# A change to a kernel

A Trainium2 kernel in raw Bass. Each change is traced through the code before it is run; then its result is given, and at the end why.

## The inputs

From the reference program:

~~~python
D_MODEL = 1024
BATCH = 1
SEQ = 256
DEPTH = 1
N_HEADS_DIL = 6
N_HEADS_MOBA = 6
N_HEADS_MEM = 4
N_HEADS_MIX = N_HEADS_DIL + N_HEADS_MOBA + N_HEADS_MEM
HEAD_DIM = D_MODEL // N_HEADS_MIX
W_DIL = N_HEADS_DIL * HEAD_DIM
W_MOBA = N_HEADS_MOBA * HEAD_DIM
W_MEM = N_HEADS_MEM * HEAD_DIM
MIX_WIDTH = W_DIL + W_MOBA + W_MEM
IN_WIDTH = 3 * W_DIL + 3 * W_MOBA + W_MEM
DIL_CONFIGS = ((128, 1), (512, 4), (2048, 16))
BAND_BLOCK = 128
MOBA_BLOCK = 256
MOBA_TOPK = 3
MOBA_QBLOCK = 128
MEM_LEN = 256
PEER_HEADS = 8
PEER_NKEYS = 128
PEER_EXPERTS = PEER_NKEYS * PEER_NKEYS
PEER_TOPK = 16
PEER_DKEY = 256
PEER_CHUNK = 128
RMS_EPS = 1e-6
NEG_INF = -1e30
DEPTH_2 = 2
CHUNK = 64
Q_BLOCK = 128
EPS = 1e-6
HEAD_DIM_2 = 64
FOX_HEADS = 8
FOX_W = FOX_HEADS * HEAD_DIM_2
SB_HEADS = 8
SB_W = SB_HEADS * HEAD_DIM_2
MLA_HEADS = 8
MLA_Q_RANK = 384
MLA_KV_RANK = 256
MLA_NOPE = 64
MLA_ROPE = 32
MLA_V = 64
MLA_W = MLA_HEADS * MLA_V
ROPE_BASE = 10000.0
N_BRANCH = 3
def setup_inputs(seed=0):
    out = dict(first_inputs(seed))
    for name, value in second_inputs(seed + 1).items():
        if name != "x":
            out[name + "_2"] = value
    return out
def setup_inputs(seed=0):
    import zlib
    import numpy as np
    out = dict(_drawn_inputs(seed))
    spreads = {}
    factors = {'qg_dil': 4.753,
     'kg_dil': 4.646,
     'qg_moba': 3.911,
     'kg_moba': 4.167,
     'qg_mem': 4.331,
     'kg_mem': 3.908,
     'g_memtok': 3.229,
     'og_dil': 3.725,
     'og_moba': 3.534,
     'og_mem': 4.26,
     'g_ffn': 2.944,
     'g_mix_2': 2.832,
     'b_ada_2': 5.403,
     'g_mla_q_2': 8.0,
     'w_mla_uq_2': 2.874,
     'g_mla_kv_2': 8.0}
    for name, (base, spread) in spreads.items():
        noise = np.random.default_rng([zlib.crc32(name.encode()), seed]).standard_normal(out[name].shape)
        drawn = base * np.exp(spread * noise) if base else spread * noise
        out[name] = jnp.asarray(drawn.astype(out[name].dtype))
    for name, factor in factors.items():
        out[name] = (out[name] * factor).astype(out[name].dtype)
    return out
~~~

## The kernel

This version passes the check below. Parts that the changes do not touch are left out, as marked.

~~~python
import math
from contextlib import ExitStack
import numpy as np
import concourse.bass as bass
from concourse import mybir
F32 = mybir.dt.float32
F32R = mybir.dt.float32r
U32 = mybir.dt.uint32
I32 = mybir.dt.int32
ALU = mybir.AluOpType
ACT = mybir.ActivationFunctionType
AX_X = mybir.AxisListType.X
P = 128
D = 1024
DC = D // P
S = 256
# ... lines 17 to 19 left out
SCALE = 1.0 / math.sqrt(HD)
MLA_SCALE = 96 ** -0.5
NLAYER = 2
FT = 22
NKEY = 128
LOWEST = -3.0e38
RING = 6
# ... lines 27 to 33 stand in the diff
S_V = S_MEM + MEM_K
S_MEM_V = S_V + W_IN_V // 2
S_VM = S_MEM_V + MEM_V
S_OUT1 = S_VM + W_IN_V // 2
# ... lines 38 to 44 stand in the diff
LAYER_ROWS = [r + j for r, n in ((R_QL, 3), (R_KVL, 2), (R_F, 1), (R_KR, 2), (R_FQK, 8), (R_FV, 4),
                                 (R_SQK, L_SLOTS - R_SQK)) for j in range(n)]
# ... lines 47 to 49 left out
assert S_LAYER % RING == 0 and L_SLOTS % RING == 0
# ... lines 51 to 53 left out
assert len(FIRST_ROWS) == S_OUT1
T_QK, T_MEM, T_V, T_MEM_V, T_VM, T_PQ, T_KEYS, T_LAYER = (
# ... lines 56 to 62 stand in the diff
    return 32 if h // 2 == L_F else 512
LT_QL, LT_KVL, LT_F, LT_KR, LT_FQK, LT_FV, LT_SQK, LT_SV, LT_UQ, LT_UK, LT_UV, LT_GATE, L_TILES = (
    int(x) for x in np.cumsum([0, 3, 2, 1, 2, 8, 2, 8, 2, 8, 4, 2, 24]))
assert L_TILES % 2 == 0
W_MIX, W_FFN, L_WIDE = 0, 1, 2
# ... lines 68 to 81 left out
C_ONES, C_BONES, C_IDENT, C_TRI, C_CAUS, C_CHNK, C_SB01, C_SBNEG, C_IOTA, C_IOTA16, C_INV, C_KEEP = (
# ... lines 83 to 131 left out
def build(nc, stream, consts, early, vecs, x_in, mem_in, keys_in, pos_in, cond_in, sel_in, ada_in, out):
    with ExitStack() as ctx:
        def sb(name, shape, dt=F32):
            return ctx.enter_context(nc.sbuf_tensor(name, shape, dt))
        def sem(name):
            return ctx.enter_context(nc.semaphore(name))
        ring = sb("ring", [P, RING, 1024])
        xT = sb("xT", [P, DC, S])
        uT_at = nc.sbuf_base
        uT = sb("uT", [P, DC, S])
        cst = sb("cst", [P, C_KEEP])
# ... lines 143 to 150 left out
        u_hi = nc.alloc_sbuf_tensor_at("u_hi", [P, DC, S], F32R, offset=sq_at)
        u_lo = nc.alloc_sbuf_tensor_at("u_lo", [P, DC, S], F32R, offset=uT_at)
        part_hi = sb("part_hi", [P, 4, 512], F32R)
        lo_at = nc.sbuf_base
        part_lo = sb("part_lo", [P, 4, 512], F32R)
# ... lines 156 to 178 left out
        cut = Cut()
# ... lines 180 to 185 left out
        bias = cut(12, 384)
# ... lines 187 to 191 left out
        oT = cut(8, S)
        ada_early = cut(8, D)
        cut = Cut()
        cut.at = AHEAD * S
        qry_at = cut.at
        qry = cut(16, S)
        keysT = cut(16, 128)
        query_end = cut.at
        cut.at = qry_at
# ... lines 201 to 204 left out
        cut.at = query_end
# ... lines 206 to 218 left out
        G = arena[:, :].rearrange("p (i t) -> p i t", i=NKEY)
# ... lines 220 to 224 left out
        cut = Cut()
        cut.at = shared_end
# ... lines 227 to 256 left out
        assert cut.at <= NKEY * S
# ... lines 258 to 262 left out
        f_hi = nc.alloc_sbuf_tensor_at("f_hi", [P, DC, FW], F32R, offset=arena_at + 4 * gates_at)
        f_lo = nc.alloc_sbuf_tensor_at("f_lo", [P, DC, FW], F32R, offset=arena_at + 4 * (gates_at + DC * FW))
# ... lines 265 to 271 stand in the diff
        EXP_AT, TURN_AT, LAST_LOWS = AHEAD - 9, AHEAD - 3, 6
        bank = [ctx.enter_context(nc.psum_tensor(f"bank{i}", [P, 512], F32)) for i in range(8)]
        ONES = cst[:, C_ONES:C_ONES + P]
        BONES = cst[:, C_BONES:C_BONES + P]
        IDENT = cst[:, C_IDENT:C_IDENT + P]
        TRI = cst[:, C_TRI:C_TRI + P]
        loaded = [sem(f"slot{i}_loaded") for i in range(RING)]
# ... lines 279 to 286 left out
        pos_loaded = sem("pos_loaded")
        keys_loaded = sem("keys_loaded")
# ... lines 289 to 305 left out
        p_normed = sem("mixed_normed_chunk_ready")
# ... lines 307 to 310 left out
        tile_full = sem("tile_full")
        tile_out = sem("tile_evicted")
# ... lines 313 to 333 left out
        pg_out = sem("pick_grid_evicted")
        ada_loaded = [sem(f"ada_late{i}_loaded") for i in range(6)]
# ... lines 336 to 342 stand in the diff
        rows_set = sem("forget_rows_of_ones_set")
        cum_moved = sem("forget_sums_moved")
# ... lines 345 to 351 left out
        turn_ready = sem("angles_ready")
# ... lines 353 to 395 left out
        def _(sp):
            for k in range(4):
                sp.dma_start(xT[:, 2 * k:2 * k + 2, :], x_in[:, 2 * k:2 * k + 2, :]).then_inc(x_loaded[k], 16)
            for s in range(2):
                sp.dma_start(ring[:, s, :], stream[s]).then_inc(loaded[s], 16)
            sp.dma_start(memT, mem_in).then_inc(mem_loaded, 16)
            for s in range(2, RING):
                sp.dma_start(ring[:, s, :], stream[s]).then_inc(loaded[s], 16)
            sp.dma_start(erl, early).then_inc(early_loaded, 16)
            sp.dma_start(cst[:, 512:C_KEEP], consts[:, 512:C_KEEP]).then_inc(cst_loaded, 16)
            sp.dma_start(cond[:, :], cond_in).then_inc(cond_loaded, 16)
            sp.dma_start(pos_i[:, :], pos_in).then_inc(pos_loaded, 16)
            nfirst = (S_PEER // RING) - 1
            for n in range(RING, 5 * RING):
                sp.wait_ge(slot_begun, n + 2 - RING)
                row = FIRST_ROWS[n] if n < S_OUT1 else n
                sp.dma_start(ring[:, n % RING, :], stream[row]).then_inc(loaded[n % RING], 16)
            with sp.Fori(5, 1 + nfirst) as it:
                for s in range(RING):
                    sp.wait_ge(slot_begun, it * RING + (s + 2 - RING))
                    sp.dma_start(ring[:, s, :], stream[it * RING + s]).then_inc(loaded[s], 16)
            sp.wait_ge(mix_taken, M_OUT1)
            sp.dma_start(keysT, keys_in).then_inc(keys_loaded, 16)
            def refill(it, s, row):
                sp.wait_ge(slot_begun, it * RING + (s + 2 - RING))
                sp.dma_start(ring[:, s, :], stream[row]).then_inc(loaded[s], 16)
# ... lines 422 to 445 left out
            with sp.Fori(0, NLAYER) as l:
                for n in range(L_SLOTS):
                    sp.wait_ge(slot_begun, l * L_SLOTS + (S_LAYER + n + 2 - RING))
                    sp.dma_start(ring[:, n % RING, :], stream[l * L_SLOTS + (S_LAYER + LAYER_ROWS[n])])\
                        .then_inc(loaded[n % RING], 16)
            for pair in range(4):
                sp.wait_ge(fin_ready, pair * 2 + 2)
                sp.dma_start(out[:, pair * 2:pair * 2 + 2, :], uT[:, pair * 2:pair * 2 + 2, :]).then_inc(stored, 16)
            sp.wait_ge(stored, 64)
        @block.tensor
        def _(pe):
            def slot(n, uses=0):
                pe.wait_ge(loaded[n % RING], (uses + (n // RING + 1)) * 16)
                return ring[:, n % RING, :]
            def free_bank(t, more=0):
                if not isinstance(more, int) or t >= 2:
                    pe.wait_ge(tile_out, more + (t - 1))
                return bank[t % 2]
            def linear(n, t, src, kc, uses=0, more=0, width=P, fresh=None):
                w = slot(n, uses)
                b = free_bank(t, more)
                for c in range(kc):
                    if fresh is not None:
                        pe.wait_ge(fresh[0], fresh[1] + (c + 1))
                    m = pe.matmul(b[0:width, 0:S], w[:, c * width:(c + 1) * width], src[:, c, :],
                                  start=c == 0, stop=c == kc - 1)
                    if c == 0:
                        m.then_inc(slot_begun, 1)
                m.then_inc(tile_full, 1)
                return m
# ... lines 476 to 548 left out
            def project_values(kind):
                n, t, src, per, width = pieces[kind]
# ... lines 551 to 553 left out
                if k == 0:
                    pe.wait_ge(tile_out, t)
# ... lines 556 to 562 left out
                if c == DC - 1:
                    m.then_inc(tile_full, 2)
# ... lines 565 to 570 left out
            for a in range(16 + 3):
# ... lines 572 to 585 left out
                if 0 <= a - 3:
                    if a - 3 in (0, 6, 10):
                        pe.wait_ge(tile_out, {0: T_V, 6: T_MEM_V, 10: T_VM}[a - 3] + 2)
# ... lines 589 to 606 left out
            pe.wait_ge(tile_out, T_PQ)
# ... lines 608 to 612 left out
            for j in range(4, 8):
                mix_part(j, PAIR_CHUNK, True, True)
                for c in {4: (), 5: (0, 1), 6: (2, 3), 7: (4, 5)}[j]:
# ... lines 616 to 633 stand in the diff
                    cc = (h % 2) * 4 + c
                    hi = part_hi[:, h % 4, c * width:(c + 1) * width]
                    lo = part_lo[:, h % 4, c * width:(c + 1) * width]
                    o, first, last = outs(cc)
                    if fresh is not None:
                        pe.wait_ge(fresh[0], fresh[1] + (cc + 1))
                    m = pe.matmul(o, hi, u(cc), start=first, stop=False, **flags)
                    if c == 0 and h % 2 == 0:
                        m.then_inc(slot_begun, 1)
                    m = pe.matmul(o, hi, l(cc), start=False, stop=False, **flags)
                    if c == 0:
                        m.then_inc(half_begun, 1)
                    m = pe.matmul(o, lo, u(cc), start=False, stop=last, **flags)
# ... lines 647 to 670 stand in the diff
                expert_act(i, i, 0)
            with pe.Fori(1, AHEAD // 6 - 1) as it:
# ... lines 673 to 714 left out
            for l in range(NLAYER):
                uses, tiles = l * (L_SLOTS // RING), l * L_TILES
                before, wide = l * L_HALVES + PEER_HALVES, l * (L_WIDE * DC)
# ... lines 718 to 722 left out
                def project(n, t, fresh=None, width=P):
# ... lines 724 to 727 left out
                    m.then_inc(tile_full, 1)
                def project_tokens(n, t):
                    pe.wait_ge(tile_out, tiles + (T_LAYER + t))
                    for c in range(DC):
                        h = 2 * n + c
                        pe.wait_ge(lo_ready, before + (h + 1))
                        hi, lo = part_hi[:, h % 4, :], part_lo[:, h % 4, :]
                        for tt in range(2):
# ... lines 736 to 740 left out
                            if tt == 0:
                                m.then_inc(half_begun, 1)
                            m = pe.matmul(o, u_hi[:, c, rows], lo, start=False, stop=c == DC - 1)
                    m.then_inc(tile_full, 2)
# ... lines 745 to 767 left out
                for j in range(8):
# ... lines 769 to 775 left out
                    m.then_inc(tile_full, 1)
                for j in range(4):
# ... lines 778 to 784 left out
                    m.then_inc(tile_full, 1)
# ... lines 786 to 789 left out
                def gate_logits(j):
# ... lines 791 to 794 left out
                    m.then_inc(tile_full, 1)
# ... lines 796 to 880 left out
                before = l * L_HALVES + (PEER_HALVES + LH_FFN)
# ... lines 882 to 888 left out
                def ffn_up(f, k, more, before, fresh=None):
                    if f >= 2:
                        pe.wait_ge(silu_done, more + (f - 1))
                    ffn_in(k, 2 * (f % 2), before, fresh).then_inc(g_full, 1)
                    if f >= 2:
                        pe.wait_ge(h_ready, more + (f - 1))
                    ffn_in(k + 1, 1 + 2 * (f % 2), before).then_inc(up_full, 1)
# ... lines 896 to 919 left out
        def _(act):
            def evict(t, dst, more=0, func=ACT.Copy, scale=1.0, bias=0.0, width=S, rows=P, cols=None):
                act.wait_ge(tile_full, more + (t + 1))
                src = bank[t % 2][0:rows, 0:width]
                return act.activation(dst, src, func, scale=scale, bias=bias).then_inc(tile_out, 1)
            def square(dst, src, scale=D ** -0.5):
                return act.activation(dst, src, ACT.Square, scale=scale)
            def root_of(dst, src, scale=1.0):
                return act.activation(dst, src, ACT.Sqrt, scale=scale, bias=small[:, 0:1])
            act.dma_start(cst[:, 0:512], consts[:, 0:512]).then_inc(ones_loaded, 16)
# ... lines 930 to 938 left out
            act.wait_ge(mem_loaded, 16)
            for c in range(DC):
                m = square(sq[:, c, :], memT[:, c, :])
            m.then_inc(mem_sq, 1)
# ... lines 943 to 949 stand in the diff
                if p >= 1:
                    act.wait_ge(pnorm_ready, p)
                act.activation(root[:, :], bank[6 + p % 2][:, :], ACT.Sqrt, scale=1.0 / HD,
                               bias=small[:, 0:1]).then_inc(proot_ready, 1)
# ... lines 954 to 965 left out
            def exps(a):
# ... lines 967 to 970 left out
                for qt in range(2):
                    lo, hi = (0, w) if qt == 0 else (w, w + 256)
                    m = act.activation(pr_sb[:, a % 3, lo:hi], sc_sb[:, a % 3, lo:hi], ACT.Exp,
                                       bias=small[:, 8 + 2 * (a % 3) + qt:9 + 2 * (a % 3) + qt],
                                       accum_out=small[:, 16 + 2 * (a % 3) + qt:17 + 2 * (a % 3) + qt])
                m.then_inc(exp_done, 1)
            def copy(a):
# ... lines 978 to 981 left out
                act.activation(pt_sb[:, a % 2, 0:w], bank[4][:, 0:w], ACT.Copy).then_inc(pt_copied, 1)
            def square_pair(p):
                act.wait_ge(out_taken, p + 1)
                square(sq[:, p, :], oT[:, PAIR_CHUNK[p], :], 1.0).then_inc(og_sq, 1)
            for a in range(16 + 2):
                if a in (3, 7, 13):
                    t, v, width = {3: (T_V, v_dil, 384), 7: (T_MEM_V, v_mem, 256), 13: (T_VM, v_moba, 384)}[a]
# ... lines 989 to 1007 left out
            root_of(wgt2[:, 0, :], bank[4][:, 0:S], 1.0 / 384).then_inc(og_root, 1)
# ... lines 1009 to 1019 stand in the diff
                    fetch_early(2)
            def gelu(i, more, dst=None):
                act.wait_ge(a_full, more + (i + 1))
                if i >= AHEAD + 2:
# ... lines 1024 to 1040 stand in the diff
                evict(T_KEYS + j, simi[:, j // 4, (j % 4) * 4:(j % 4) * 4 + 4, :].rearrange("p a b -> p (a b)"),
                      width=512)
            act.drain().then_inc(gelu_done, 1)
            def column_distance(q, it):
                if not isinstance(it, int):
                    act.wait_ge(pg_full, it * 4 + (q - 3))
                elif q:
                    act.wait_ge(a_full, AHEAD - 1 if q == 1 else AHEAD)
                for t in (2, 3):
                    act.activation(hot_j[q][:, t, :], cst[:, C_IOTA:C_IOTA + P], ACT.Abs,
                                   bias=pickT[:, 3, bass.ds(it * 16 + q * 4 + t, 1)])
            def last_columns(q):
                last = hot_j[q][:, 2:4, :].rearrange("p a b -> p (a b)")
                act.activation(last, last, ACT.Relu, scale=-1.0, bias=1.0).then_inc(col_last, 1)
            with act.Fori(0, AHEAD // 6 - 2) as it:
                for r in range(6):
                    high_parts(r + 2, it, 6)
                    gelu(r, it * 6, G[:, bass.ds(it * 6 + r, 1), :].rearrange("p a b -> p (a b)"))
            for i in range(AHEAD - 12, AHEAD):
# ... lines 1060 to 1065 left out
                if i == TURN_AT:
# ... lines 1067 to 1069 left out
                    act.activation(pickT[:, 2, :], bank[3][:, 0:S], ACT.Copy).then_inc(turn_out, 1)
# ... lines 1071 to 1081 left out
            def keep_grid(q, it):
                act.wait_ge(pg_scaled, it * 4 + (q + 1))
                act.activation(G[:, AHEAD:NKEY, bass.ds(it * 16 + q * 4, 4)],
                               bank[GRID_BANK[q]][:, :].rearrange("p (t i) -> p i t", t=4)[:, AHEAD:NKEY, :],
                               ACT.Copy).then_inc(pg_out, 1)
# ... lines 1087 to 1094 left out
            def fetch_ada(n, more):
                act.dma_start(ada_late[:, n % 6, :], ada_in[more + (ADA_EARLY + n)]).then_inc(ada_loaded[n % 6], 16)
# ... lines 1097 to 1104 left out
            k0 = 2 * AHEAD
# ... lines 1106 to 1111 left out
            turns = (NLAYER * ADA - ADA_EARLY) // 6
# ... lines 1113 to 1119 left out
            act.wait_ge(ada_used, (turns - 1) * 6 + 1)
# ... lines 1121 to 1134 left out
            def high_chunk(c, at, shift):
                act.wait_ge(u_chunk, at + (c + 1))
                act.activation(u_hi[:, c, :], uT[:, c, :], ACT.Identity, bias=shift).then_inc(uhi_chunk, 1)
            for l in range(NLAYER):
# ... lines 1139 to 1141 left out
                uses, wide = l * (L_SLOTS // RING), l * (L_WIDE * DC)
# ... lines 1143 to 1154 left out
                def ev_heads(t, dst, scale=1.0):
                    act.wait_ge(tile_full, tiles + (T_LAYER + t + 1))
                    for i in range(2):
                        m = act.activation(dst[i], bank[t % 2][i * HD:(i + 1) * HD, 0:S], ACT.Copy, scale=scale)
                    m.then_inc(tile_out, 1)
# ... lines 1160 to 1180 left out
                for k in range(1, L_UQ + 1):
# ... lines 1182 to 1194 left out
                    if k == L_FQK + 4:
# ... lines 1196 to 1199 left out
                        act.activation(fb[0:8, 3, :], fb[0:8, 2, :], ACT.Ln, bias=1.0).then_inc(f_ready, 1)
# ... lines 1201 to 1209 left out
                def unit_exps(u):
                    if UNITS[u][0] == BREAK:
# ... lines 1212 to 1216 left out
                        act.activation(e, e, ACT.Ln, bias=1.0).then_inc(ln_ready, 1)
# ... lines 1218 to 1221 left out
                    for qt, lo, hi in ((0, 0, P), (1, P, 384)):
                        k = 2 * (a % 3) + qt
                        m = act.activation(pr_sb[:, a % 3, lo:hi], sc_sb[:, a % 3, lo:hi], ACT.Exp,
                                           bias=small[:, 8 + k:9 + k], accum_out=small[:, 16 + k:17 + k])
                    m.then_inc(exp_done, 1)
                def unit_copy(u):
# ... lines 1228 to 1232 left out
                    act.activation(pt_sb[:, a % 2, 0:384], bank[4 + u % 2][:, 0:384], ACT.Copy).then_inc(pt_copied, 1)
# ... lines 1234 to 1260 left out
                def merged_high(c):
                    act.wait_ge(merged_ready, l * DC + (c + 1))
                    act.activation(m_hi[:, c, :], merged[:, c, :], ACT.Copy).then_inc(mhi_chunk, 1)
# ... lines 1264 to 1299 left out
                def silu(f, more):
                    act.wait_ge(gate_scaled, more + (f + 1))
                    g = act2[:, f % 2, :]
                    act.activation(g, g, ACT.Silu, bias=small[:, 57 + f % 2:58 + f % 2]).then_inc(silu_done, 1)
                before = l * L_HALVES + (PEER_HALVES + LH_FFN)
                def ffn_high(k, it=0):
                    split_slot(S_LAYER + L_FFN + k, k, uses + it, before + it * 12)
# ... lines 1307 to 1310 left out
                with act.Fori(0, (FT - 2) // 2) as it:
# ... lines 1312 to 1321 left out
        def _(pool):
            def low_half(n, h, before):
# ... lines 1324 to 1333 stand in the diff
                elif q:
                    pool.wait_ge(a_full, AHEAD - 1 if q == 1 else AHEAD)
                for t in (0, 1):
                    at = it * 16 + q * 4 + t
                    m = pool.tensor_scalar(hot_j[q][:, t, :], cst[:, C_IOTA:C_IOTA + P], pickT[:, 1, at:at + 1], None,
# ... lines 1339 to 1348 left out
        def _(v):
# ... lines 1350 to 1366 left out
            for p in range(9):
                if p < 8:
                    v.wait_ge(tile_out, T_QK + 2 * p + 2)
# ... lines 1370 to 1394 left out
            def modulation_early(n):
                if n < 8:
                    v.wait_ge(cond_ready, 1)
                v.wait_ge(ada_early_loaded[n % 8], 16 * (n // 8 + 1))
                w = ada_early[:, n % 8, :]
                v.tensor_tensor_reduce(w, w, cond[:, :], 1.0, 0.0, ALU.mult, ALU.add,
                                       mod[:, 0, n:n + 1]).then_inc(ada_early_used, 1)
            def top(a):
# ... lines 1403 to 1412 left out
                else:
                    for qt, lo, hi in ((0, 0, P), (1, P, 384)):
                        m = v.tensor_tensor_reduce(sc_sb[:, a % 3, lo:hi], b[:, lo:hi], bias[:, at, lo:hi],
                                                   1.0, LOWEST, ALU.add, ALU.max, mx[:, qt:qt + 1])
# ... lines 1417 to 1420 left out
            def normalise(a):
# ... lines 1422 to 1426 left out
                for qt in range(2):
                    lo, hi = (0, w) if qt == 0 else (w, w + 256)
# ... lines 1429 to 1434 stand in the diff
            for a in range(16 + 4):
                if a < 16:
                    top(a)
                if 0 <= a - 1 < 16:
                    normalise(a - 1)
                if a >= 5 and a % 2:
# ... lines 1441 to 1446 stand in the diff
                    normed(oT[:, c, :], oT[:, c, :], vec[:, V_OG + c:V_OG + c + 1], r, og_chunk)
            for g, (r, src, pairs) in enumerate(((rstd[:, 0:S], root[:, 0:S], (0, 1, 2)),
                                                 (rstd[:, S:2 * S], root[:, S:2 * S], (3, 4)),
                                                 (wgt2[:, 1, :], wgt2[:, 0, :], (5, 6, 7)))):
                v.wait_ge(og_root, g + 1)
# ... lines 1452 to 1501 stand in the diff
                v.drain()
# ... lines 1503 to 1514 left out
            for tt in range(2):
                v.wait_ge(tile_out, T_KEYS + 4 * (tt + 1))
# ... lines 1517 to 1519 left out
                v.wait_ge(tile_out, T_KEYS + 8)
# ... lines 1521 to 1559 left out
            def row_hots(q, it):
                if not isinstance(it, int):
# ... lines 1562 to 1564 left out
                for t in range(4):
                    m = v.tensor_scalar(hot_i[q][:, t, :], cst[:, C_IOTA:C_IOTA + P],
                                        pickT[:, 0, bass.ds(it * 16 + q * 4 + t, 1)],
                                        pickT[:, 2, bass.ds(it * 16 + q * 4 + t, 1)], ALU.is_equal, ALU.mult)
                m.then_inc(hot_ready, 1)
            def scale_grid(q, it):
                v.wait_ge(pg_full, it * 4 + (q + 1))
# ... lines 1572 to 1588 stand in the diff
            with v.Fori(1, S // 16) as it:
                for q in range(4):
                    scale_grid(q, it - 1)
                    row_hots(q, it)
# ... lines 1593 to 1603 stand in the diff
                v.tensor_tensor(w_lo[:, i % 2, :], src, w_hi[:, i % 2, :], ALU.subtract).then_inc(w_ready, 1)
            def weigh(i, more, gi):
                v.wait_ge(gelu_done, more + (i + 2))
                v.wait_ge(y_step, more + (i - 1))
                v.tensor_tensor(wgt2[:, i % 2, :], act2[:, i % 2, :], gi, ALU.mult)
                v.drain()
                split_weights(wgt2[:, i % 2, :], i)
            def weigh_ahead(i, it):
                if i >= 2 or not isinstance(it, int):
                    v.wait_ge(y_step, it * 12 + (i - 1))
                split_weights(G[:, bass.ds(it * 12 + i, 1), :].rearrange("p a b -> p (a b)"), i)
            def modulation(r, it):
                v.wait_ge(ada_loaded[r], it * 16 + 16)
                w = ada_late[:, r, :]
                v.tensor_tensor_reduce(w, w, cond[:, :], 1.0, 0.0, ALU.mult, ALU.add,
# ... lines 1619 to 1629 left out
            with v.Fori(1, AHEAD // 12) as it:
                sum_ahead(it)
            v.wait_ge(pg_out, S // 4)
            k0 = 2 * AHEAD
            low_parts(k0, 0)
            low_parts(k0 + 1, 0)
            weigh(AHEAD, 0, G[:, AHEAD, :])
            low_parts(k0 + 2, 0)
            low_parts(k0 + 3, 0)
            weigh(AHEAD + 1, 0, G[:, AHEAD + 1, :])
            turns = (NLAYER * ADA - ADA_EARLY) // 6
            with v.Fori(0, turns) as it:
                for r in range(6):
                    low_parts(k0 + 2 * r + 4, it)
                    modulation(r, it)
# ... lines 1645 to 1655 stand in the diff
                v.drain()
                for k, (col, gv) in enumerate(((8, VL_GMIX), (32, VL_GFFN))):
                    v.scalar_tensor_tensor(gmod[:, l, 8 * k:8 * k + 8], mod[:, l, col:col + 8], 1.0,
                                           vec[:, vl + gv:vl + gv + 8], ALU.add, ALU.mult)
            for c in range(DC):
                if c == 6:
                    v.wait_ge(y_step, NKEY)
                elif c % 2 == 0:
                    v.wait_ge(y_bank, c // 2 + 1)
                v.tensor_tensor(xT[:, c, :], bank[4 + c // 2][:, (c % 2) * S:(c % 2 + 1) * S], xT[:, c, :],
                                ALU.add).then_inc(x_chunk, 1)
            def normed_chunks(w, at, gain, shift):
# ... lines 1668 to 1670 left out
                for c in range(DC + 1):
# ... lines 1672 to 1674 left out
                    if c:
                        v.wait_ge(uhi_chunk, at + c)
                        v.scalar_tensor_tensor(u_lo[:, c - 1, :], uT[:, c - 1, :], shift(c - 1), u_hi[:, c - 1, :],
                                               ALU.add, ALU.subtract).then_inc(ulo_chunk, 1)
            for l in range(NLAYER):
# ... lines 1680 to 1692 left out
                before, wide = l * L_HALVES + PEER_HALVES, l * (L_WIDE * DC)
                def weight_low(h):
                    v.wait_ge(hi_ready, before + (h + 1))
                    w = half_width(h)
                    v.tensor_tensor(part_lo[:, h % 4, 0:w], ring[:, slot_of_half(h) % RING, (h % 2) * w:(h % 2 + 1) * w],
                                    part_hi[:, h % 4, 0:w], ALU.subtract).then_inc(lo_ready, 1)
# ... lines 1699 to 1702 left out
                for k in range(1, L_UQ):
# ... lines 1704 to 1706 left out
                    if k == L_F + 1:
                        v.wait_ge(tile_out, l * L_TILES + T_LAYER + LT_KVL + 2)
# ... lines 1709 to 1726 left out
                    if k == L_FQK + 3:
                        v.wait_ge(rope_ready, 1)
                        v.wait_ge(tile_out, l * L_TILES + T_LAYER + LT_KR + 2)
# ... lines 1730 to 1745 left out
                v.wait_ge(tile_out, l * L_TILES + T_LAYER + LT_UQ + 8)
# ... lines 1747 to 2061 left out
~~~

## The check

Each version is built for the chip and then run in the instruction-level simulator with its race detector on. The run must end, and the outputs must be finite and agree with the reference within bounds. A version can fail by a data race, a semaphore race, a deadlock, NaN or inf, wrong values, a read of memory that it has not written, or a refusal by the build. The simulator fills memory that was never written with NaN and refuses most reads of bytes that still belong to an earlier tile.

## Change 1, to the kernel above

~~~diff
--- before.py
+++ after.py
@@ -27,7 +27,7 @@
 W_IN_QK, W_IN_V, MEM_K, MEM_V, W_OUT1, PEER_Q = 14, 8, 2, 2, 8, 16
 ADA = 48
 PEER_SLOTS = 2 * NKEY
-ADA_EARLY = 24
+ADA_EARLY = 18
 AHEAD = 48
 S_QK = 0
 S_MEM = S_QK + W_IN_QK
@@ -38,7 +38,9 @@
 S_PQ = S_OUT1 + W_OUT1
 S_PEER = S_PQ + PEER_Q
 S_LAYER = S_PEER + PEER_SLOTS
-PEER_HALVES = 2 * PEER_SLOTS
+PQ_PLAIN = 2
+PQ_HALVES = 2 * (PEER_Q - PQ_PLAIN)
+PEER_HALVES = PQ_HALVES + 2 * PEER_SLOTS
 L_QL, L_KVL, L_F, L_KR, L_FQK, L_FV, L_SQK, L_SV, L_UQ, L_UK, L_UV, L_GATE, L_WO, L_OUT, L_FFN, L_SLOTS = (
     int(x) for x in np.cumsum([0, 3, 2, 1, 2, 8, 4, 8, 4, 4, 2, 2, 24, 12, 8, 3 * FT]))
 R_F, R_FQK, R_FV, R_KR, R_QL, R_KVL, R_SQK = (int(x) for x in np.cumsum([0, 1, 8, 4, 2, 3, 2]))
@@ -56,7 +58,7 @@
     int(x) for x in np.cumsum([0, W_IN_QK, 2, 2, 2, 2, PEER_Q, 8]))
 LH_IN, LH_GATE, LH_WO, LH_OUT, LH_FFN, L_HALVES = (
     int(x) for x in np.cumsum([0, 2 * L_UQ, 48, 24, 16, 6 * FT]))
-assert all(h % 4 == 0 for h in (PEER_HALVES, LH_GATE, LH_WO, LH_OUT, LH_FFN, L_HALVES))
+assert all(h % 4 == 0 for h in (PQ_HALVES, PEER_HALVES, LH_GATE, LH_WO, LH_OUT, LH_FFN, L_HALVES))
 def slot_of_half(h):
     return h // 2 if h < LH_GATE else L_GATE + (h - LH_GATE) // 2
 def half_width(h):
@@ -265,7 +267,7 @@
         assert 2 * DC * FW <= 24 * S
         sq_latent = sc_sb[:, 0:2, :].rearrange("p a b -> p (a b)").rearrange("p (a b) -> p a b", b=S)
         sq_kv = sc_sb[:, 2:3, :].rearrange("p a b -> p (a b)").rearrange("p (a b) -> p a b", b=S)
-        tab = oT[:, 0:5, :]
+        tab = bias[:, :, :].rearrange("p a b -> p (a b)")[:, 0:5 * S].rearrange("p (a b) -> p a b", a=5)
         sp_sb = arena[:, fb_at:fb_at + 3 * 384].rearrange("p (a b) -> p a b", a=3)
         pos_i = sb("pos_i", [P, S], I32)
         GRID_BANK = (2, 3, 0, 1)
@@ -336,7 +338,8 @@
         half_begun = sem("half_slot_begun")
         hi_ready = sem("high_parts_ready")
         lo_ready = sem("low_parts_ready")
-        usplit_ready = sem("normed_parts_ready")
+        phi_chunk = sem("mixed_normed_high_chunk_ready")
+        plo_chunk = sem("mixed_normed_low_chunk_ready")
         ada_used = sem("ada_used")
         ada_early_loaded = [sem(f"ada_early{i}_loaded") for i in range(8)]
         ada_early_used = sem("ada_early_used")
@@ -616,18 +619,6 @@
                     mixed_sum(c)
             mixed_sum(6)
             mixed_sum(7)
-            for j in range(PEER_Q):
-                linear(S_PQ + j, T_PQ + j, uT, DC, fresh=(p_normed, 0) if j == 0 else None)
-            pe.wait_ge(keys_loaded, 16)
-            pe.wait_ge(tile_out, T_KEYS)
-            for j in range(8):
-                tt, g0 = j // 4, (j % 4) * 4
-                b = free_bank(T_KEYS + j)
-                for g in range(4):
-                    side, h = (g0 + g) // 8, (g0 + g) % 8
-                    m = pe.matmul(b[:, g * P:(g + 1) * P], qry[:, 2 * h + side, tt * P:(tt + 1) * P],
-                                  keysT[:, g0 + g, :], start=True, stop=True)
-                m.then_inc(tile_full, 1)
             def passes(h, before, outs, u, l, fresh=None, width=P, bank_done=None, **flags):
                 pe.wait_ge(lo_ready, before + (h + 1))
                 for c in range(4):
@@ -647,24 +638,43 @@
                     if bank_done is not None and cc in (1, 3, 5):
                         m.then_inc(bank_done, 1)
                 return m
+            for j in range(PEER_Q):
+                if j < PQ_PLAIN:
+                    linear(S_PQ + j, T_PQ + j, uT, DC, fresh=(p_normed, 0) if j == 0 else None)
+                    continue
+                b = free_bank(T_PQ + j)
+                for h in (2 * (j - PQ_PLAIN), 2 * (j - PQ_PLAIN) + 1):
+                    m = passes(h, 0, lambda c: (b[:, 0:S], c == 0, c == DC - 1),
+                               lambda c: u_hi[:, c, :], lambda c: u_lo[:, c, :],
+                               (plo_chunk, 0) if j == PQ_PLAIN else None)
+                m.then_inc(tile_full, 1)
+            pe.wait_ge(keys_loaded, 16)
+            pe.wait_ge(tile_out, T_KEYS)
+            for j in range(8):
+                tt, g0 = j // 4, (j % 4) * 4
+                b = free_bank(T_KEYS + j)
+                for g in range(4):
+                    side, h = (g0 + g) // 8, (g0 + g) % 8
+                    m = pe.matmul(b[:, g * P:(g + 1) * P], qry[:, 2 * h + side, tt * P:(tt + 1) * P],
+                                  keysT[:, g0 + g, :], start=True, stop=True)
+                m.then_inc(tile_full, 1)
             def expert_act(i, k, turns, slots=12):
                 more = turns * 6
                 if not isinstance(more, int) or i >= 2:
                     pe.wait_ge(gelu_done, more + i)
                 for h in (2 * k, 2 * k + 1):
-                    m = passes(h, turns * (2 * slots), lambda c: (bank[i % 2][:, 0:S], c == 0, c == DC - 1),
+                    m = passes(h, turns * (2 * slots) + PQ_HALVES, lambda c: (bank[i % 2][:, 0:S], c == 0, c == DC - 1),
                                lambda c: u_hi[:, c, :], lambda c: u_lo[:, c, :])
                 m.then_inc(a_full, 1)
             def expert_sum(i, k, turns, experts=6, slots=12):
                 first = i == 0 and isinstance(turns, int)
                 pe.wait_ge(w_ready, turns * experts + (i + 1))
                 for h in (2 * k, 2 * k + 1):
-                    m = passes(h, turns * (2 * slots), lambda c: (bank[4 + c // 2][:, (c % 2) * S:(c % 2 + 1) * S],
+                    m = passes(h, turns * (2 * slots) + PQ_HALVES, lambda c: (bank[4 + c // 2][:, (c % 2) * S:(c % 2 + 1) * S],
                                                                     first and c % 2 == 0, False),
                                lambda c: w_hi[:, i % 2, :], lambda c: w_lo[:, i % 2, :],
                                bank_done=y_bank if i == NKEY - 1 else None, skip_group_check=True)
                 m.then_inc(y_step, 1)
-            pe.wait_ge(usplit_ready, 1)
             for i in range(6):
                 if i < 2:
                     pe.wait_ge(tile_out, T_LAYER - 1 + i)
@@ -943,7 +953,7 @@
             def fetch_early(b):
                 if b:
                     act.wait_ge(ada_early_used, 8 * b)
-                for k in range(8):
+                for k in range(min(8, ADA_EARLY - 8 * b)):
                     act.dma_start(ada_early[:, k, :], ada_in[8 * b + k]).then_inc(ada_early_loaded[k], 16)
             def pair_root(p):
                 act.wait_ge(psum_ready, p + 1)
@@ -1009,11 +1019,35 @@
             for c in range(DC):
                 act.wait_ge(mix_taken, c + 1)
                 square(sq[:, c, :], xT[:, c, :]).then_inc(p_sq, 1)
+            def split_half(n, h, uses, before, width=512):
+                act.wait_ge(loaded[n % RING], (uses + (n // RING + 1)) * 16)
+                if not isinstance(before, int) or before + h >= 4:
+                    act.wait_ge(half_begun, before + (h - 2))
+                act.activation(part_hi[:, h % 4, 0:width], ring[:, n % RING, (h % 2) * width:(h % 2 + 1) * width],
+                               ACT.Copy).then_inc(hi_ready, 1)
+            def split_slot(n, k, uses, before):
+                for h in (2 * k, 2 * k + 1):
+                    split_half(n, h, uses, before)
+            def high_parts(k, turns, slots=12):
+                split_slot(S_PEER + k, k, turns * (slots // RING), turns * (2 * slots) + PQ_HALVES)
+            def query_high(h):
+                split_half(S_PQ + PQ_PLAIN + h // 2, h, 0, 0)
             act.wait_ge(p_sum, 1)
             root_of(root[:, 0:S], bank[0][:, 0:S]).then_inc(p_root, 1)
+            query_high(0)
+            query_high(1)
+            for c in range(DC):
+                act.wait_ge(p_normed, c + 1)
+                act.activation(u_hi[:, c, :], uT[:, c, :], ACT.Copy).then_inc(phi_chunk, 1)
+            query_high(2)
+            query_high(3)
             for j in range(PEER_Q):
+                if 2 <= j < PEER_Q - 2:
+                    query_high(2 * j)
                 evict(T_PQ + j, qry[:, j, :])
-                if j == 8:
+                if 2 <= j < PEER_Q - 2:
+                    query_high(2 * j + 1)
+                if j == 6:
                     act.wait_ge(turn_ready, 1)
                     act.activation(cosT[:, :], tab[:, 0, :], ACT.Sin)
                     act.activation(sinT[:, :], tab[:, 1, :], ACT.Sin).then_inc(rope_ready, 1)
@@ -1024,17 +1058,6 @@
                     act.wait_ge(w_ready, more + (i - 1))
                 act.activation(act2[:, i % 2, :] if dst is None else dst, bank[i % 2][:, 0:S], ACT.Gelu)\
                     .then_inc(gelu_done, 1)
-            def split_half(n, h, uses, before, width=512):
-                act.wait_ge(loaded[n % RING], (uses + (n // RING + 1)) * 16)
-                if not isinstance(before, int) or before + h >= 4:
-                    act.wait_ge(half_begun, before + (h - 2))
-                act.activation(part_hi[:, h % 4, 0:width], ring[:, n % RING, (h % 2) * width:(h % 2 + 1) * width],
-                               ACT.Copy).then_inc(hi_ready, 1)
-            def split_slot(n, k, uses, before):
-                for h in (2 * k, 2 * k + 1):
-                    split_half(n, h, uses, before)
-            def high_parts(k, turns, slots=12):
-                split_slot(S_PEER + k, k, turns * (slots // RING), turns * (2 * slots))
             high_parts(0, 0)
             high_parts(1, 0)
             for j in range(8):
@@ -1324,10 +1347,11 @@
                 pool.wait_ge(hi_ready, before + (h + 1))
                 pool.tensor_tensor(part_lo[:, h % 4, :], ring[:, n % RING, (h % 2) * 512:(h % 2 + 1) * 512],
                                    part_hi[:, h % 4, :], ALU.subtract).then_inc(lo_ready, 1)
+            pool.wait_ge(lo_ready, PQ_HALVES)
             with pool.Fori(0, (AHEAD - LAST_LOWS) // 6) as it:
                 for r in range(6):
                     for h in (2 * r, 2 * r + 1):
-                        low_half(S_PEER + r, h, it * 12)
+                        low_half(S_PEER + r, h, it * 12 + PQ_HALVES)
             def column_hots(q, it):
                 if it:
                     pool.wait_ge(pg_full, it * 4 + (q - 3))
@@ -1429,6 +1453,13 @@
                     pr = pr_sb[:, a % 3, lo:hi]
                     m = v.tensor_scalar(pr, pr, r[:, qt:qt + 1], None, ALU.mult)
                 m.then_inc(prob_ready, 1)
+            def rest_of_half(n, h, before):
+                v.wait_ge(hi_ready, before + (h + 1))
+                v.tensor_tensor(part_lo[:, h % 4, :], ring[:, n % RING, (h % 2) * 512:(h % 2 + 1) * 512],
+                                part_hi[:, h % 4, :], ALU.subtract).then_inc(lo_ready, 1)
+            def rest_of_slot(n, k, before):
+                for h in (2 * k, 2 * k + 1):
+                    rest_of_half(n, h, before)
             def take(p):
                 v.wait_ge(pv_full, 2 * p + 2)
                 v.tensor_copy(oT[:, PAIR_CHUNK[p], :], bank[6 + p % 2][:, 0:S]).then_inc(out_taken, 1)
@@ -1441,6 +1472,13 @@
                     take((a - 5) // 2)
                 if 2 <= a < 10:
                     modulation_early(a - 2)
+            v.wait_ge(pos_loaded, 16)
+            ang, kf, t1 = tab[:, 2, :], tab[:, 3, :], tab[:, 4, :]
+            v.tensor_copy(t1, pos_i[:, :])
+            v.drain()
+            v.tensor_scalar(ang, t1, cst[:, C_INV:C_INV + 1], None, ALU.mult)
+            v.drain()
+            MAGIC = 12582912.0
             def group_normed(r, pairs):
                 for p in pairs:
                     c = PAIR_CHUNK[p]
@@ -1452,50 +1490,53 @@
                 v.reciprocal(r, src)
                 v.drain()
                 group_normed(r, pairs)
+            def turn_table(k):
+                r = tab[:, k, :]
+                v.tensor_scalar(kf, ang, 1.0 / (2 * math.pi), 0.25 if k == 0 else 0.0, ALU.mult, ALU.add)
+                v.drain()
+                v.tensor_scalar(kf, kf, MAGIC, None, ALU.add)
+                v.drain()
+                v.tensor_scalar(kf, kf, MAGIC, None, ALU.subtract)
+                v.drain()
+                v.scalar_tensor_tensor(r, kf, -6.28125, ang, ALU.mult, ALU.add)
+                v.drain()
+                v.scalar_tensor_tensor(r, kf, -0.0019340515136718750, r, ALU.mult, ALU.add)
+                v.drain()
+                v.scalar_tensor_tensor(r, kf, -(2 * math.pi - 6.28125 - 0.0019340515136718750), r, ALU.mult, ALU.add)
+                v.drain()
+                if k == 0:
+                    v.tensor_scalar(r, r, math.pi / 2, None, ALU.add)
+                    v.drain()
+                v.tensor_scalar(r, r, 3.1415925, -3.1415925, ALU.min, ALU.max)
+                v.drain()
+                if k == 1:
+                    v.tensor_scalar(r, r, cst[:, C_INV + 1:C_INV + 2], None, ALU.mult)
             for j in range(M_OUT1):
                 v.wait_ge(mix_full, j + 1)
                 v.tensor_tensor(xT[:, j, :], bank[j][:, 0:S], xT[:, j, :], ALU.add).then_inc(mix_taken, 1)
+                if j in (3, 4):
+                    turn_table(j - 3)
+                if j == 4:
+                    v.drain().then_inc(turn_ready, 1)
+                if j in (5, 6):
+                    modulation_early(2 * j - 2)
+                    modulation_early(2 * j - 1)
             v.wait_ge(p_root, 1)
             v.reciprocal(rstd[:, 0:S], root[:, 0:S])
             v.drain()
             for c in range(DC):
                 normed(uT[:, c, :], xT[:, c, :], vec[:, V_GFFN + c:V_GFFN + c + 1], rstd[:, 0:S], p_normed)
+            v.wait_ge(tile_full, T_PQ + PQ_PLAIN)
+            for c in range(DC):
+                v.wait_ge(phi_chunk, c + 1)
+                v.tensor_tensor(u_lo[:, c, :], uT[:, c, :], u_hi[:, c, :], ALU.subtract).then_inc(plo_chunk, 1)
+            for h in range(PQ_HALVES):
+                rest_of_half(S_PQ + PQ_PLAIN + h // 2, h, 0)
+                if h % 4 == 3 and h < 16:
+                    modulation_early(12 + h // 4)
+                if h >= 24 and h % 2:
+                    modulation_early(4 + h // 2)
             v.drain()
-            v.tensor_copy(u_hi[:, :, :], uT[:, :, :])
-            v.wait_ge(pos_loaded, 16)
-            ang, kf, t1 = tab[:, 2, :], tab[:, 3, :], tab[:, 4, :]
-            v.tensor_copy(t1, pos_i[:, :])
-            v.drain()
-            v.tensor_scalar(ang, t1, cst[:, C_INV:C_INV + 1], None, ALU.mult)
-            v.drain()
-            MAGIC = 12582912.0
-            for k in range(2):
-                r = tab[:, k, :]
-                v.tensor_scalar(kf, ang, 1.0 / (2 * math.pi), 0.25 if k == 0 else 0.0, ALU.mult, ALU.add)
-                v.drain()
-                v.tensor_scalar(kf, kf, MAGIC, None, ALU.add)
-                v.drain()
-                v.tensor_scalar(kf, kf, MAGIC, None, ALU.subtract)
-                v.drain()
-                v.scalar_tensor_tensor(r, kf, -6.28125, ang, ALU.mult, ALU.add)
-                v.drain()
-                v.scalar_tensor_tensor(r, kf, -0.0019340515136718750, r, ALU.mult, ALU.add)
-                v.drain()
-                v.scalar_tensor_tensor(r, kf, -(2 * math.pi - 6.28125 - 0.0019340515136718750), r, ALU.mult, ALU.add)
-                v.drain()
-                if k == 0:
-                    v.tensor_scalar(r, r, math.pi / 2, None, ALU.add)
-                    v.drain()
-                v.tensor_scalar(r, r, 3.1415925, -3.1415925, ALU.min, ALU.max)
-                v.drain()
-                if k == 1:
-                    v.tensor_scalar(r, r, cst[:, C_INV + 1:C_INV + 2], None, ALU.mult)
-            v.drain().then_inc(turn_ready, 1)
-            for n in range(8, 24):
-                modulation_early(n)
-            v.drain()
-            v.wait_ge(tile_full, T_KEYS)
-            v.tensor_tensor(u_lo[:, :, :], uT[:, :, :], u_hi[:, :, :], ALU.subtract).then_inc(usplit_ready, 1)
             def top16(groups, width, src, rest, val, idx):
                 for g in groups:
                     v.max(val(g)[:, 0:8], src(g))
@@ -1572,17 +1613,12 @@
                 part = G[:, 0:AHEAD, bass.ds(it * 16 + q * 4, 4)]
                 v.tensor_tensor(part, bank[GRID_BANK[q]][:, :].rearrange("p (t i) -> p i t", t=4)[:, 0:AHEAD, :], part,
                                 ALU.mult).then_inc(pg_scaled, 1)
-            def rest_of_slot(n, k, before):
-                for h in (2 * k, 2 * k + 1):
-                    v.wait_ge(hi_ready, before + (h + 1))
-                    v.tensor_tensor(part_lo[:, h % 4, :], ring[:, n % RING, (h % 2) * 512:(h % 2 + 1) * 512],
-                                    part_hi[:, h % 4, :], ALU.subtract).then_inc(lo_ready, 1)
-            v.wait_ge(lo_ready, 2 * (AHEAD - LAST_LOWS))
+            v.wait_ge(lo_ready, PQ_HALVES + 2 * (AHEAD - LAST_LOWS))
             for k in range(AHEAD - LAST_LOWS, AHEAD - 1):
-                rest_of_slot(S_PEER + k, k, 0)
+                rest_of_slot(S_PEER + k, k, PQ_HALVES)
             v.wait_ge(turn_out, 1)
             row_hots(0, 0)
-            rest_of_slot(S_PEER + AHEAD - 1, AHEAD - 1, 0)
+            rest_of_slot(S_PEER + AHEAD - 1, AHEAD - 1, PQ_HALVES)
             for q in range(1, 4):
                 row_hots(q, 0)
             v.wait_ge(gelu_done, AHEAD + 1)
@@ -1593,11 +1629,11 @@
             for q in range(4):
                 scale_grid(q, S // 16 - 1)
                 if q == 1:
-                    rest_of_slot(S_PEER + AHEAD, AHEAD, 0)
+                    rest_of_slot(S_PEER + AHEAD, AHEAD, PQ_HALVES)
             v.drain().then_inc(ada_used, 1)
             v.wait_ge(cond_ready, 1)
             def low_parts(k, turns):
-                rest_of_slot(S_PEER + k, k, turns * 24)
+                rest_of_slot(S_PEER + k, k, turns * 24 + PQ_HALVES)
             def split_weights(src, i):
                 v.tensor_copy(w_hi[:, i % 2, :], src)
                 v.drain()
@@ -1645,11 +1681,6 @@
                     low_parts(k0 + 2 * r + 5, it)
                     weigh(AHEAD + r + 2, it * 6, G[:, bass.ds(it * 6 + AHEAD + r + 2, 1), :].rearrange("p a b -> p (a b)"))
                 keep_modulation(it * 6 + ADA_EARLY)
-            with v.Fori(turns, (NKEY - AHEAD - 2) // 6) as it:
-                for r in range(6):
-                    low_parts(k0 + 2 * r + 4, it)
-                    low_parts(k0 + 2 * r + 5, it)
-                    weigh(AHEAD + r + 2, it * 6, G[:, bass.ds(it * 6 + AHEAD + r + 2, 1), :].rearrange("p a b -> p (a b)"))
             for l in range(NLAYER):
                 vl = V_LAYER + l * VL_COLS
                 v.tensor_tensor(mod[:, l, :], mod[:, l, :], vec[:, vl + VL_BADA:vl + VL_BADA + ADA], ALU.add)
~~~

### Trace

1. Inventory, in diff order.
- Constants: `ADA_EARLY` 24→18. `PQ_PLAIN = 2` and `PQ_HALVES = 2*(16-2) = 28` are new. `PEER_HALVES` = 28+512 = 540, and the assert list gains `PQ_HALVES`.
- `tab` moves from `oT[:, 0:5, :]` to the first 1280 columns of `bias`.
- Semaphores: `usplit_ready` goes; `phi_chunk` and `plo_chunk` arrive.
- PE: the query projection moves below `passes`. Tiles 0 and 1 stay `linear`; tiles 2..15 use split passes on `u_hi`/`u_lo`. Expert bases gain `PQ_HALVES`, and the `usplit_ready` wait is removed.
- ACT: `fetch_early` uses `min(8, ADA_EARLY - 8*b)`. `split_half` and its helpers move up, `query_high` is new, `u_hi` is written in chunks, and the sine block moves from `j == 8` to `j == 6`.
- Pool: waits `lo_ready >= PQ_HALVES`, and its base shifts by 28.
- DVE: angles are computed earlier, `modulation_early` is scattered, `u_lo` is chunked, there are 28 `rest_of_half` calls, bases shift, and a remainder loop is removed.

2. Constants. 540, 28 and the rest are multiples of 4, so `h % 4` ring positions stay aligned. `turns` was (96-24)//6 = 12 and becomes (96-18)//6 = 13. The removed DVE loop ran from `turns` to (128-48-2)//6 = 13: one trip before, none now. Its removal loses no work.

3. `tab` in `bias`. `bias = cut(12, 384)` holds 4608 columns, so 1280 fit. Is bias still read when `t1` is written? The printed reader, `top(a)`, runs on DVE for a < 16, and the `t1` copy follows that whole loop on the same queue. DVE is strict FIFO, and a drain in `top(a)` stands between the earlier input read and the later write. The write to `ang` is drained before `turn_table`, and `turn_ready` is raised by a drain after `turn_table(1)`. The rest of the arena layout is left out.

4. `u_hi` and `u_lo`. `u_hi` aliases `sq` and `u_lo` aliases `uT`. ACT writes `u_hi[:, c]` after `p_sum` and after `p_normed >= c+1`. DVE overwrites `uT` in place only after `tile_full >= T_PQ + 2`, when both plain tiles have finished reading it, and after `phi_chunk >= c+1`, when ACT has read that chunk. PE waits `plo_chunk >= cc+1` in its first pass half. Both aliases are covered. The removed `usplit_ready` wait is replaced by that per-chunk wait, which reaches 8 during half 0 and so covers all later halves.

5. Half counters. `query_high` runs 0,1 and then 2,3 before the loop; for j = 2..13 it gives 2j and 2j+1, which is 4..27. The total is 28, equal to `PQ_HALVES`. `split_half` with h = 4 waits `half_begun >= 2`: half 1 has begun, so half 0's reads of part slot 0 are past. MATMULs complete in program order, per the Trainium skill's TensorE page, so this reuse is ordered.

6. ACT/PE progress at j = 2. `query_high(4)` needs PE to begin half 1 of tile 2. That tile's `free_bank` needs `tile_out >= T_PQ+1`, given by evict 0, already issued. `query_high(5)` comes after evict 2 and needs half 2, in tile 3, whose bank needs evict 1. No cycle here. At j = 6, `query_high(12)` needs `half_begun >= 10`, so tile 6 is in progress. Its bank needs evict 4, which is done. Evict 6 needs halves 8 and 9, both split long before.

7. Early modulation count. The attention loop gives n = 0..7. j = 5 gives 8, 9 and j = 6 gives 10, 11. In the 28-half loop, h = 3, 7, 11, 15 give 12, 13, 14, 15, and h = 25, 27 give 16, 17. Eighteen in all, matching `ADA_EARLY`, and `fetch_early(2)` loads min(8, 2) = 2 rows, slots 0 and 1. The totals agree; the order against ACT still has to be followed.

8. Where does `fetch_early(2)` stand? It follows the Sin lines at the same indent, so it is inside `if j == 6`. It begins with `act.wait_ge(ada_early_used, 8 * b)`, that is >= 16. The sixteenth increment is `modulation_early(15)`, which DVE issues after `rest_of_half` for h = 15. That call waits `hi_ready >= 16`.

9. How many high halves has ACT issued by then? Trip j = 6 runs `query_high(12)`, the evict, `query_high(13)`, and then the `if`. Halves 0..13 are issued, so `hi_ready` = 14. Halves 14 and 15 belong to trip j = 7, behind the blocked wait on ACT's in-order queue.

10. DVE at that moment: h = 12 and h = 13 pass (13 and 14). h = 14 needs `hi_ready >= 15` and blocks. The modulations done are 0..7, 8..11 and 12, 13, 14: fifteen increments. ACT wants 16 and has 15; DVE wants 15 and has 14. Can anything else raise either counter? The printed increments of `hi_ready` all come from ACT's `split_half`, and `ada_early_used` rises only in DVE's `modulation_early`. The old code issued n = 8..23 on DVE without depending on ACT halves, so its `fetch_early(2)` at j = 8 could be met. The new dependency closes a cycle on every schedule.

11. Could the run stop earlier? `modulation_early(8..11)` needs `fetch_early(1)`, whose call is left out; nothing printed makes it fail. `turn_ready` precedes the norm on DVE and is met.

12. Remaining places. Pool waits `lo_ready >= 28`, and its base plus h starts at 28; DVE's later wait, 28 + 2*(48-6), agrees. `expert_act` and `expert_sum` bases match `high_parts`. Query tiles use ring slots S_PQ+2..S_PQ+15; `passes` raises `slot_begun` once per slot, on the even half, so SP's refill count holds. Apart from the first query tiles, these are downstream of the stall.

13. Weighing. Steps 3 to 6 show the new buffers and reuse ordered. Steps 8 to 10 give a certain cycle: ACT at `fetch_early(2)` in trip j = 6 waits for DVE's modulation 15, which sits behind half 15, which ACT would split only in trip j = 7. No data fault is seen before it. The forecast is a deadlock in the query projection.

Verdict before the run: it deadlocks (chance of passing: 3 in 100).

### Result

The version deadlocked.

~~~text
DeadlockException: Deadlock detected!
simulate(): machine quiescent with 17 timeline(s) still parked — deadlock:
  core 0 I-10364: parked on SemWait { wait: SyncWait { sync_type: semaphore, id: 185, ant_name: Some("ada_early_used"), wait_mode: sem_ge_imm, wait_value: Some(16), wait_reg: None }, receive_overhead_ns: 4 }
  core 0 I-13435: parked on SemWait { wait: SyncWait { sync_type: semaphore, id: 173, ant_name: Some("low_parts_ready"), wait_mode: sem_ge_imm, wait_value: Some(28), wait_reg: None }, receive_overhead_ns: 8 }
  core 0 I-14170: parked on SemWait { wait: SyncWait { sync_type: semaphore, id: 172, ant_name: Some("high_parts_ready"), wait_mode: sem_ge_imm, wait_value: Some(15), wait_reg: None }, receive_overhead_ns: 7 }
[cut]
~~~

## Trying a fix

Steps 8 to 10 found it. I-10364 is ACT's `ada_early_used` >= 16 and I-14170 DVE's `high_parts_ready` >= 15; I-13435, Pool's 28, follows. The message is cut. The fetch must follow half 15 and precede half 25's consumer: trip 8 satisfies both.

~~~diff
--- before.py
+++ after.py
@@ -1052,4 +1052,5 @@
                     act.activation(cosT[:, :], tab[:, 0, :], ACT.Sin)
                     act.activation(sinT[:, :], tab[:, 1, :], ACT.Sin).then_inc(rope_ready, 1)
+                if j == 8:
                     fetch_early(2)
             def gelu(i, more, dst=None):
~~~

By the end of trip 8 ACT has issued halves 0 to 17, so DVE can finish half 15 and modulation 15, the sixteenth increment. Rows 16 and 17 are fetched before DVE asks for them after halves 25 and 27. The sine block stays at trip 6. The remaining risk is a second fault hidden by the stall: the overlap of `tab` in `bias` with a left-out tile, or a left-out loop over `turns`. Both seem less likely than a pass. Chance of passing: 82 in 100.

The patched version deadlocked.

~~~text
DeadlockException: Deadlock detected!
simulate(): machine quiescent with 62 timeline(s) still parked — deadlock:
  core 0 I-10437: parked on SemWait { wait: SyncWait { sync_type: semaphore, id: 171, ant_name: Some("half_slot_begun"), wait_mode: sem_ge_imm, wait_value: Some(29), wait_reg: None }, receive_overhead_ns: 8 }
  core 0 I-10439: parked on DeviceAcquire { device: Engine { engine: Activation, component: WAIT_STAGE }, role: OTHER, parts: DeviceParts { mask: 65535, mode: 0 } }
  core 0 I-10441: parked on DeviceAcquire { device: Engine { engine: Activation, component: WAIT_STAGE }, role: OTHER, parts: DeviceParts { mask: 65535, mode: 0 } }
  core 0 I-10443: parked on DeviceAcquire { device: Engine { engine: Activation, component: WAIT_STAGE }, role: OTHER, parts: DeviceParts { mask: 65535, mode: 0 } }
[cut]
~~~

### A second try, on top of the first

The first fault is gone and one it hid shows: ACT is past trip 8 and parks at `half_slot_begun` >= 29, I-10437; the printed entries after it queue behind it on Activation, and the rest is cut. In `split_half` the wait is `before + h - 2`. With `PQ_HALVES` = 28 as `before`, `high_parts(0, 0)` asks for 26 and 27, and `high_parts(1, 0)` for 28 and 29. PE's queries give 28; the 29th comes in `expert_act(0, 0, 0)`, after the eight key tiles. Their banks need ACT's evictions, which follow the blocked split. With the old base 0, h < 4 skipped the wait. The wait protects the part slot of query half 27, so it must stay. Moving slot 1's split behind the evictions and their drain breaks the cycle, since expert 0 needs slot 0 only.

~~~diff
--- before.py
+++ after.py
@@ -1061,9 +1061,9 @@
                     .then_inc(gelu_done, 1)
             high_parts(0, 0)
-            high_parts(1, 0)
             for j in range(8):
                 evict(T_KEYS + j, simi[:, j // 4, (j % 4) * 4:(j % 4) * 4 + 4, :].rearrange("p a b -> p (a b)"),
                       width=512)
             act.drain().then_inc(gelu_done, 1)
+            high_parts(1, 0)
             def column_distance(q, it):
                 if not isinstance(it, int):
~~~

All eight key tiles can now be evicted. `expert_act(0, 0, 0)` then uses halves 0 and 1 of slot 0, whose low parts Pool makes after `lo_ready` reaches 28, and raises `half_begun` to 29 and 30. That frees `high_parts(1, 0)` and the first split of the loop, which wants 30. The order of halves is unchanged. A third hidden fault remains possible: modulation 17 runs after half 27, unordered with the first gelu writes, or `tab` may overlap a left-out tile. Chance of passing: 80 in 100.

The patched version passed the check.

The run confirms that the patched version completes with accepted values; it was not run on a chip. Both edits cure real cycles, and the change's split queries stay. Deferring all of slot 1 gives up its overlap with the key evictions; with the wait kept, only half 3 had to move. Try 2's "so it must stay" is false for the four halves of `high_parts(0, 0)` and `high_parts(1, 0)`: before them ACT evicts query tile 15, and that `evict` waits for the `tile_full` raised by the last matmul of half 27, so the part slots of query halves 24 to 27 are already free. Skipping the `half_begun` wait for these four halves would also break the cycle, with no split moved. Try 1's "precede half 25's consumer" is false: PE can use half 25 without `modulation_early(16)`, because DVE raises `lo_ready` for that half first. DVE makes the low part of half 26 only after that modulation, so the fetch must precede `evict` of query tile 15. Another place to mend is the wait in `fetch_early`: slots 0 and 1 are free after ten modulations.

## Why change 1 failed

On in-order queues, an engine's wait must be satisfiable by increments that need nothing queued behind that wait. The rule comes from the code's queues. Before the change, DVE's late modulations waited for no ACT half, and base 0 let a ring's first four halves skip the reuse wait; a nonzero base makes them wait for the ring's earlier user. The Trainium skill's page Debugging Trainium Hangs names unsatisfiable waits as a cause, so a chip would hang too.

The trace in hindsight. The forecast was right, by the reported cause, and steps 8 to 10 decided it. The message confirms the values waited for; the counts reached, 15 and 14, come from the code. Step 4 is false at "reaches 8 during half 0": `cc = (h % 2) * 4 + c` gives half 0 only chunks 0 to 3, so the wait reaches 4 there and 8 in half 1; later halves remain covered. Step 12 matched the expert bases but never ran `high_parts(1, 0)` against `half_begun`, so it missed the second cycle, which the first try's run exposed; that try's forecast looked for hidden faults elsewhere. Step 11 rested on the left-out call of `fetch_early(1)`; DVE's stop at half 14, later in its queue, shows that it got past n = 8 to 11. The patched version keeps the wait for 16 modulations and meets it in trip 8.

To carry over. When work on one engine is interleaved into a loop paced by another, run both queues to each blocking wait and count the increments available there. When a counter's base moves off zero, recheck the first-use waits that the old base skipped.
